# A change to a kernel

A Trainium2 kernel in raw Bass. Each change is traced through the code before it is run; then its result is given, and at the end why.

## The inputs

From the reference program:

~~~python
D_MODEL = 1024
BATCH = 1
SEQ = 128
DEPTH = 2
DEC_BATCH = 1
DEC_SEQ = 256
PAST_LEN = 128
GRID_W = 64
EPS = 1e-6
NEG_BIG = -1e30
ATTN_QBLK = 128
A_HEADS = 4
A_DIM = 32
ROPE_BASE = 10000.0
B_HEADS = 4
B_DK = 64
B_DV = 64
B_CHUNK = 32
C_HEADS = 4
C_DIM = 64
NA_WIN_H = 8
NA_WIN_W = 16
NA_QW = 16
NA_KW = NA_QW + NA_WIN_W
D_GROUPS = 4
D_GROUP_DIM = 64
A_W = A_HEADS * 2 * A_DIM
B_KW = B_HEADS * B_DK
B_VW = B_HEADS * B_DV
C_W = C_HEADS * C_DIM
D_W = D_GROUPS * D_GROUP_DIM
MIX_W = A_W + B_VW + C_W + D_W
PROJ_SPLITS = (A_W, A_W, A_W, B_KW, B_KW, B_KW, B_VW, B_VW, C_W, C_W, C_W, D_W)
PROJ_W = 3 * A_W + 3 * B_KW + 2 * B_VW + 3 * C_W + D_W
N_EXPERTS = 16
N_GROUPS = 4
TOP_K = 2
D_EXPERT = 512
kernel_name = "hybrid_dit_prefix_step"
_drawn_inputs = setup_inputs
def setup_inputs(seed: int = 0) -> dict:
    key = jax.random.key(seed)
    ks = jax.random.split(key, 26)
    f32 = jnp.float32
    nrm = lambda k, shape, s: jax.random.normal(k, shape, f32) * s
    return {
        "x_prompt": nrm(ks[0], (BATCH, SEQ, D_MODEL), 1.0),
        "x_sample": nrm(ks[1], (DEC_BATCH, DEC_SEQ, D_MODEL), 1.0),
        "cache_diff_k": nrm(ks[2], (DEC_BATCH, DEPTH, A_HEADS, PAST_LEN, 2 * A_DIM), 1.0),
        "cache_diff_v": nrm(ks[3], (DEC_BATCH, DEPTH, A_HEADS, PAST_LEN, 2 * A_DIM), 1.0),
        "cache_na_k": nrm(ks[4], (DEC_BATCH, DEPTH, C_HEADS, PAST_LEN, C_DIM), 1.0),
        "cache_na_v": nrm(ks[5], (DEC_BATCH, DEPTH, C_HEADS, PAST_LEN, C_DIM), 1.0),
        "state_hgrn": nrm(ks[6], (DEC_BATCH, DEPTH, 2, B_HEADS, B_DK, B_DV), 0.5),
        "c": nrm(ks[7], (DEC_BATCH, D_MODEL), 1.0),
        "c_ctx": nrm(ks[8], (D_MODEL,), 1.0),
        "norm1_g": 1.0 + nrm(ks[9], (DEPTH, D_MODEL), 0.05),
        "norm2_g": 1.0 + nrm(ks[10], (DEPTH, D_MODEL), 0.05),
        "ada_w": nrm(ks[11], (DEPTH, D_MODEL, 6 * D_MODEL), 0.5 * D_MODEL ** -0.5),
        "ada_b": nrm(ks[12], (DEPTH, 6 * D_MODEL), 0.02),
        "w_in": nrm(ks[13], (DEPTH, D_MODEL, PROJ_W), D_MODEL ** -0.5),
        "w_out": nrm(ks[14], (DEPTH, MIX_W, D_MODEL), MIX_W ** -0.5),
        "diff_lambda": nrm(ks[15], (DEPTH, 4, A_DIM), 0.1),
        "diff_subln_g": 1.0 + nrm(ks[16], (DEPTH, 2 * A_DIM), 0.05),
        "hgrn_lb_logits": nrm(ks[17], (DEPTH, 2, B_KW), 0.5),
        "hgrn_norm_g": 1.0 + nrm(ks[18], (DEPTH, B_DV), 0.05),
        "na_rpb": nrm(ks[19], (DEPTH, C_HEADS, 2 * NA_WIN_H - 1, 2 * NA_WIN_W - 1), 0.5),
        "router_w": nrm(ks[20], (D_MODEL, N_EXPERTS), D_MODEL ** -0.5),
        "router_b": nrm(ks[21], (N_EXPERTS,), 0.01),
        "moe_w_gate": nrm(ks[22], (DEPTH, N_EXPERTS, D_MODEL, D_EXPERT), D_MODEL ** -0.5),
        "moe_w_up": nrm(ks[23], (DEPTH, N_EXPERTS, D_MODEL, D_EXPERT), D_MODEL ** -0.5),
        "moe_w_down": nrm(ks[24], (DEPTH, N_EXPERTS, D_EXPERT, D_MODEL), D_EXPERT ** -0.5),
        "final_norm_g": 1.0 + nrm(ks[25], (D_MODEL,), 0.05),
    }
def setup_inputs(seed=0):
    import zlib
    import numpy as np
    out = dict(_drawn_inputs(seed))
    spreads = {}
    factors = {'state_hgrn': 8.0, 'hgrn_norm_g': 4.049}
    for name, (base, spread) in spreads.items():
        noise = np.random.default_rng([zlib.crc32(name.encode()), seed]).standard_normal(out[name].shape)
        drawn = base * np.exp(spread * noise) if base else spread * noise
        out[name] = __import__('jax').numpy.asarray(drawn.astype(out[name].dtype))
    for name, factor in factors.items():
        out[name] = (out[name] * factor).astype(out[name].dtype)
    return out
~~~

## The kernel

This version passes the check below. Parts that the changes do not touch are left out, as marked.

~~~python
import math
from contextlib import ExitStack
import numpy as np
import concourse.bass as bass
from concourse import mybir
F32 = mybir.dt.float32
U32 = mybir.dt.uint32
ALU = mybir.AluOpType
ACT = mybir.ActivationFunctionType
AX = mybir.AxisListType.X
P = 128
D = 1024
KC = D // P
L = 2
NT = 3
T = NT * P
# ... lines 17 to 20 left out
NE = 16
FE = 512
FC = FE // P
BANKS = 8
# ... lines 25 to 37 left out
EXP_PER_BODY = 4
CAP = 96
SMALL = 64
FIXED = 2
CAPS = [CAP, CAP, SMALL, CAP] + [SMALL, CAP, SMALL, CAP] * 2 + [SMALL] * 4
RANKS = NE - FIXED
NLARGE = CAPS[FIXED:].count(CAP)
RANK_OF = [CAPS[FIXED:at].count(CAPS[at]) + (0 if CAPS[at] == CAP else NLARGE) for at in range(FIXED, NE)]
MAXOV = 9
QT = 32
NOWHERE = 1 << 20
EMPTY = 1024
EJOBS = ["xt0", "xt1", "zt", "a", "dn0", "dn1", "u"]
NBODY = NE // EXP_PER_BODY
LATE = 2
assert sorted(RANK_OF) == list(range(RANKS)) and RANK_OF[-LATE:] == list(range(RANKS - LATE, RANKS))
LARGE_ONLY = ("u", "dn1")
def uses_before(kind, e):
    if kind == "small":
        return sum(c == SMALL for c in CAPS[:e])
    return sum(c == CAP for c in CAPS[:e]) if kind in LARGE_ONLY else e
def use_of(kind, i, es):
    if isinstance(i, int):
        return uses_before(kind, i * EXP_PER_BODY + es)
    per_body = uses_before(kind, 2 * EXP_PER_BODY) - uses_before(kind, EXP_PER_BODY)
    return i * per_body + (uses_before(kind, EXP_PER_BODY + es) - per_body)
def cap_of(i, es):
    return CAPS[i * EXP_PER_BODY + es] if isinstance(i, int) else CAPS[EXP_PER_BODY + es]
# ... lines 66 to 109 left out
    kind = what[0]
    if kind in ("cq", "ck", "cvdu"):
# ... lines 112 to 151 left out
        for job in layer_jobs(l):
# ... lines 153 to 160 left out
        for b, kind in enumerate(EJOBS):
# ... lines 162 to 166 left out
        for n_cm, kind in enumerate(("xt0", "xt1", "a", "u", "zt", "dn0")):
# ... lines 168 to 171 left out
def hybrid_step(nc, x_prompt, x_sample, cache_diff_k, cache_diff_v, cache_na_k, cache_na_v, state_hgrn, ada_w, ada_b,
# ... lines 173 to 176 left out
    with ExitStack() as ctx:
        def sb(name, shape, dt=F32):
            return ctx.enter_context(nc.sbuf_tensor(name, shape, dt))
        def sem(name):
            return ctx.enter_context(nc.semaphore(name))
# ... lines 182 to 184 left out
        gate = sb("gate", [P, 2, D])
        big = sb("big", [P, 7168])
        dbuf = sb("dbuf", [P, 2 * DCOLS])
        bbuf = sb("bbuf", [P, 3852])
# ... lines 189 to 200 left out
        lst = sb("lst", [P, NE, 4], U32)
        lsto = sb("lsto", [P, 4], U32)
# ... lines 203 to 208 left out
        ps = ctx.enter_context(nc.psum_tensor("ps", [P, BANKS, 512], F32))
        def carve(buf, at, *shape):
            names = "abcde"[:len(shape)]
            v = buf[:, at:at + int(np.prod(shape))]
            if len(shape) == 1:
                return v
            return v.rearrange(f"p ({' '.join(names)}) -> p {' '.join(names)}", **dict(zip(names, shape)))
# ... lines 216 to 226 left out
        ckT = carve(big, NT * PTOK + HP * T, HP, 4 * P)
        xn = carve(big, 0, NT, D)
        htok = carve(big, 0, NT, D)
        xov = carve(big, 0, D)
        ybuf = carve(big, NT * D, 2, D)
        sS = carve(big, NT * D + 2 * D, FE)
        zb = carve(big, NT * D + 2 * D + FE, FE)
        sU = carve(big, NT * D + 2 * D + 2 * FE, FE)
        def by_chunk(v):
            return v.rearrange("p (c q) -> p q c", c=FC)
        def in_rows(v):
            return v.rearrange("p (q c) -> p q c", c=FC)
        def hidden_half(t, b):
            return htok[:, t, :].rearrange("p (k q a) -> p q k a", k=KC, q=KC)[:, 4 * b:4 * b + 4]
        def by_row(v):
            return v.rearrange("p (q a k) -> p q k a", q=4, k=KC)
# ... lines 243 to 248 stand in the diff
        C2 = carve(bbuf, 3 * HP * T, HP, NT, 258)
        inplace = carve(bbuf, 20 * P, 2 * NT, CAP)
        record = carve(bbuf, 20 * P + 2 * NT * CAP, 2 * NT, 3, NE)
        moved_lists = carve(bbuf, 0, RANKS, 3, RANKS)
        lists = carve(bbuf, 3 * RANKS * RANKS, 3 * NE)
        picked = carve(bbuf, 3 * RANKS * RANKS + 3 * NE, RANKS, 3)
# ... lines 255 to 277 left out
        rows = rtmp[:, :]
# ... lines 279 to 329 left out
        def rtr(*shape):
            v = carve(attT[:, :, :].rearrange("p a b -> p (a b)"), rtr_at[0], *shape)
            rtr_at[0] += int(np.prod(shape))
            return v
# ... lines 334 to 337 left out
        logit, score, selv = rtr(NT, NE), rtr(NT, NE), rtr(NT, NE)
        eqv, oh1, oh2, rest, slotc = (rtr(NT * 4, 4) for _ in range(5))
        both, tmp3 = strided(oh1, 0, [NT * NE, 2], [NE, NT], [1, NE]), rtr(2, NT, NE)
        slotf = rtr(NT, 2)
        place6, kept = rtr(2 * NT), rtr(2 * NT)
        tokf = rtr(NT)
        posn, selm = rtr(NT, NE), rtr(NT, NE)
        cnt, novv, pin, pexc, ex2 = (rtr(NE) for _ in range(5))
        above_at = rtr_at[0]
        above = rtr(RANKS, RANKS)
        perm_at = rtr_at[0]
        perm = rtr(RANKS, RANKS)
        mat, mat2 = (carve(attT[:, :, :].rearrange("p a b -> p (a b)"), at, MAXOV, NE) for at in (above_at, perm_at))
        key, erank, over, order, is_late = rtr(RANKS), rtr(NE), rtr(NE), rtr(RANKS), rtr(NE)
        oeid, orow = rtr(MAXOV), rtr(MAXOV)
        m1, m2, gsc, gsel = (rtr(NT * 4) for _ in range(4))
# ... lines 354 to 359 stand in the diff
        d_x, d_const, d_par, d_row, d_out = (sem(n) for n in ("x_landed", "consts_landed", "params_landed", "rows_landed", "outputs_stored"))
        d_st, d_y = sem("scan_states_stored"), sem("y_stored")
        d_tabs, d_nk = sem("masks_and_records_landed"), sem("new_keys_stored")
# ... lines 363 to 378 stand in the diff
        skew = nc.dram_tensor("skew_rows", (L * H * RPB_H, GRID_W, RPER), F32, kind="Internal").ap()
        d_cache, d_state, d_bias, d_fin = (sem(n) for n in ("cache_landed", "state_landed", "bias_landed", "final_gain_landed"))
        ch_dve, ch_act, ch_pool = (sem(n) for n in ("vector_step", "scalar_step", "pool_step"))
        s_expc, s_sc, s_lbl, s_lbe = (sem(n) for n in ("exp_c_ready", "silu_c_ready", "init_exponents_ready", "init_exps_ready"))
        s_ss, s_xn = (sem(n) for n in ("sumsq_ready", "xnorm_ready"))
        s_mod, s_e, s_f, s_lf = (sem(n) for n in ("modulation_ready", "exp_z_ready", "forget_ready", "log_forget_ready"))
        s_diff, s_dec, s_X = (sem(n) for n in ("exponents_ready", "decays_ready", "operands_ready"))
        s_rope, s_bias, s_mx, s_pr, s_w = (sem(n) for n in ("rope_done", "bias_masked", "neg_max_ready", "c_latent_probs_ready", "weights_ready"))
        s_pss, s_psd, s_post = (sem(n) for n in ("sub_meansq_ready", "sub_deviations_ready", "subnorm_ready"))
        s_rows, s_half, s_up = sem("modulation_blocks_read"), sem("up_halves_copied"), sem("up_halves_added")
        s_yh = sem("result_halves_copied")
        s_diag, s_sq, s_rstd = sem("gate_diagonals_ready"), sem("head_squares_ready"), sem("head_rstd_ready")
        s_x, s_rl, s_re, s_y = (sem(n) for n in ("residual_done", "logits_ready", "router_exp_ready", "result_ready"))
        def bank(job, i=0):
            b, nth = place[job]
            return b, nth + i
        def begin(pe, job, i=0):
# ... lines 396 to 401 left out
        def ready(eng, job, i=0):
            b, nth = bank(job, i)
            eng.wait_ge(full[b], nth)
            return ps[:, b, :]
        def moved(eng, job, i=0):
            b, nth = bank(job, i)
            eng.wait_ge(free[b], nth)
        def release(eng, ins, job, i=0):
            b, nth = bank(job, i)
            ins.then_inc(free[b], 1)
            eng.wait_ge(free[b], nth)
# ... lines 413 to 418 left out
        def block_read(sp, blk):
            if blk[0] == "ada":
                sp.wait_ge(s_rows, MOD_ORDER.index(blk[1:]) + 1)
# ... lines 422 to 443 left out
        def product_of(l, i, es):
            kind = "u" if cap_of(i, es) == CAP else "a"
            return (kind, l), use_of(kind, i, es)
        def queue_place(kind, e):
            return next(q for q in range(3 * NE) if queued(q) == (kind, e))
        def exponents(eng, step, l, u):
            t, hp = UNITS[u]
            c2, out = C2[:, hp, t, :], dec[u % 2]
            for n, m in enumerate(LEVELS):
# ... lines 453 to 455 left out
                step(eng.tensor_tensor(strided(out, n * 2 * P + P + m, [-P, 2], [M, nb], [1, m]), right, ref, ALU.subtract))
                step(eng.tensor_tensor(strided(out, n * 2 * P, [P, 2], [M, nb], [1, m]), ref, left, ALU.subtract))
            at = NLEV * 2 * P
            step(eng.tensor_copy(out[:, at:at + P], c2[:, 1:129]))
            step(eng.tensor_copy(out[:, at + 3 * P:at + 4 * P], c2[:, 129:257]))
            step(eng.tensor_scalar(out[:, at + P:at + 2 * P], c2[:, 129:257], -1.0, c2[:, 257:258], ALU.mult, ALU.add))
# ... lines 462 to 469 stand in the diff
        def stored(eng, l, i, c):
            n = 16 * ((NE - LATE) // 2 * l + c // 2)
            if isinstance(i, int):
                if n + 16 * (EXP_PER_BODY // 2) * i > 0:
                    eng.wait_ge(d_sc[c % 2], n + 16 * (EXP_PER_BODY // 2) * i)
            else:
                eng.wait_ge(d_sc[c % 2], i * (16 * (EXP_PER_BODY // 2)) + n)
        block = ctx.enter_context(nc.Block())
        @block.sync
        def _(sp):
            sp.dma_start(par[:, :], params).then_inc(d_par, 16)
            def overflow_weights(l):
                o_ = ov[l]
                sp.wait_ge(s_nov, l + 1)
                n_ov = sp.value_load(ovt[0:1, 0:1], min_val=0, max_val=MAXOV)
                with sp.If(n_ov > 0):
                    for q in range(3, ESLOTS):
                        blk = ("expert", l, q)
                        sp.wait_ge(landed[SLOT_OF[blk]], 16 * NTH[blk])
                    sp.wait_ge(o_["table_ready"], 1)
                    with sp.Fori(0, n_ov) as r:
# ... lines 491 to 495 left out
                        sp.wait_ge(o_["tensor"], 4 * r + 4)
                        sp.sem_inc(sync_passed, 1)
# ... lines 498 to 500 left out
            def expert_block(l, j, landed_):
                kind_, e_ = queued(j)
                view, kc = {"a": (moe_w_gate, KC), "u": (moe_w_up, KC), "dn1": (moe_w_down, FC)}[kind_]
                if e_ >= FIXED:
                    if (l, e_) not in held:
                        if e_ == FIXED:
                            sp.wait_ge(s_order, l + 1)
# ... lines 508 to 511 left out
            for l in range(L):
                for i_n, blk in enumerate(ISSUE[l]):
# ... lines 514 to 522 left out
                    elif kind == "expert":
                        if j == HELD[l]:
                            sp.wait_ge(d_g[0], 16 * (NE // 2 * l + 1))
                        if j < ESLOTS and n >= SLOTS - 1:
                            if n == SLOTS + 1:
                                ready(sp, ("wo", l, 1, NT - 1))
                            else:
                                ready(sp, ("ao", l, len(ATT) - 1))
                                ready(sp, ("bo", l, NT - 1))
# ... lines 532 to 534 left out
                    else:
                        src = (w_in if kind == "win" else w_out)[l, :, j * 512:(j + 1) * 512]
                        sp.dma_start(slot_of(n).rearrange("p (k n) -> p k n", k=KC),
                                     src.rearrange("(k p) n -> p k n", p=P)).then_inc(landed[n], 16)
                moved(sp, ("lst", l))
                sp.wait_ge(s_late, l + 1)
                for s in range(2):
                    for b in range(2):
                        moved(sp, ("gbc", l, 1, s, b))
                for b in range(2):
# ... lines 545 to 551 stand in the diff
            sp.wait_ge(d_y, 16 * NT)
            sp.wait_ge(d_out, 16 * 3 * L)
            sp.wait_ge(d_nk, 16 * L)
        @block.gpsimd
        def _(pool):
            n_pool = [0]
            def step(ins):
                n_pool[0] += 1
                ins.then_inc(ch_pool, 1)
                pool.wait_ge(ch_pool, n_pool[0])
# ... lines 562 to 572 left out
            for l in range(L):
# ... lines 574 to 602 left out
                pool.engine_nop().then_inc(s_rope, 1)
                if l == 0:
                    for rows_, src in ((yrow[0:2 * P], x_prompt[0]), (yrow[2 * P:2 * T], x_sample[0])):
                        pool.dma_start(rows_.rearrange("(p k) d -> p k d", k=2),
                                       src.unsqueeze(1).broadcast_to([src.shape[0], 2, D])).then_inc(d_init, 16)
# ... lines 608 to 661 left out
                def gather(e):
                    cap = CAPS[e]
# ... lines 664 to 671 left out
                with pool.If(n_ov > 0):
                    pool.dma_start(table.rearrange("(p r) w -> p (r w)", p=P), slots0[:, 0:4 * NE * NT]).then_inc(o_["table_cleared"], 16)
                    pool.wait_ge(o_["table_cleared"], 16)
                    pool.wait_ge(o_["slots_ready"], 1)
                    for t in range(NT):
                        for k in range(2):
                            pool.indirect_dma_start(table, bass.IndirectOffsetOnAxis(slotu[:, t, k:k + 1], 0), pay[:, t, k, :],
                                                    None).then_inc(o_["slots_scattered"], 16)
                    pool.wait_ge(o_["slots_scattered"], 16 * 2 * NT)
                    pool.wait_ge(o_["table_ready"], 1)
                    with pool.Fori(0, n_ov) as r:
                        row = pool.value_load(ovt[0:1, bass.ds(r + (1 + MAXOV), 1)], min_val=0, max_val=(NE - 1) * T + 3 * CAP)
                        pool.dma_start(lsto[0:CAP, :], table[bass.ds(row, CAP)]).then_inc(o_["list_landed"], 16)
                        pool.wait_ge(o_["list_landed"], 16 * r + 16)
                        pool.sem_inc(pool_passed, 1)
                        pool.indirect_dma_start(xov[0:CAP, :], None, hrow, bass.IndirectOffsetOnAxis(lsto[0:CAP, 0:1], 0)).then_inc(o_["gathered"], 16)
                        pool.wait_ge(o_["vector"], 4 * r + 4)
                        pool.sem_inc(pool_passed, 1)
                        pool.indirect_dma_start(yrow, bass.IndirectOffsetOnAxis(lsto[0:CAP, 1:2], 0), ybuf[0:CAP, 0, :], None,
                                                bounds_check=2 * T - 1, oob_is_err=False).then_inc(o_["stored"], 16)
                        pool.wait_ge(o_["stored"], 16 * r + 16)
                        pool.sem_inc(pool_passed, 1)
                for e in range(NE + 1):
                    if e + 2 < NE:
                        ready(pool, ("xt1", l), e)
                        if e + 2 == FIXED:
                            pool.wait_ge(s_perm, l + 1)
                        gather(e + 2)
                    if l == 0 and e == 1:
# ... lines 701 to 716 stand in the diff
        @block.scalar
        def _(act):
            n_act = [0]
            def step(ins):
                n_act[0] += 1
                ins.then_inc(ch_act, 1)
                act.wait_ge(ch_act, n_act[0])
            def apart(ins):
                n_act[0] += 1
                ins.then_inc(ch_act, 1)
            def settled():
                act.wait_ge(ch_act, n_act[0])
            def squares_of(n, t):
                if n:
                    act.wait_ge(s_x, NT * (n - 1) + t + 1)
                elif t == 0:
# ... lines 733 to 735 left out
                act.activation(rs[:, t:t + 1], ss[:, t:t + 1], ACT.Sqrt, scale=1.0 / D, bias=eps).then_inc(s_ss, 1)
# ... lines 737 to 747 left out
            def rows_out(q, rows=rows):
                if q:
                    ready(act, ("mod", q - 1))
                act.wait_ge(s_rows, 4 * (q + 1))
                act.activation(rows, ps[:, MOD_BANK, :], ACT.Copy).then_inc(free[MOD_BANK], 1)
# ... lines 753 to 787 left out
            act.activation(e1, par_c, ACT.Exp, scale=-1.0).then_inc(s_expc, 1)
            for l in range(L):
# ... lines 790 to 800 left out
                act.activation(E, Z, ACT.Exp, scale=-1.0).then_inc(s_e, 1)
# ... lines 802 to 839 left out
                def attend(i):
                    if i < len(ATT):
# ... lines 842 to 849 left out
                        else:
                            scale = 32 ** -0.5 if m == "A" else 64 ** -0.5
# ... lines 852 to 915 left out
                act.activation(score, logit, ACT.Exp, scale=-1.0).then_inc(s_re, 1)
# ... lines 917 to 922 left out
                def expert(i, es, first=False, last=False, next_=True):
                    e = i * EXP_PER_BODY + es
                    if not last:
                        p = ready(act, ("a", l), e)
                        if not first:
                            moved(act, *product_of(l, i, es - 1))
                        if cap_of(i, es) == CAP:
                            act.activation(by_chunk(sS)[0:CAP], in_rows(p)[0:CAP], ACT.Silu)
                            release(act, act.activation(by_chunk(sU)[2 * QT:CAP], in_rows(p)[CAP:P], ACT.Copy), ("a", l), e)
                        else:
                            act.activation(by_chunk(sS)[0:SMALL], in_rows(p)[SMALL:P], ACT.Silu).then_inc(s_silu, 1)
                    if not first and (last or next_):
                        p, cap = ready(act, ("zt", l), e - 1), cap_of(i, es - 1)
                        release(act, act.activation(last_products if last else products_turned(cap), turned_rows(p, cap), ACT.Copy), ("zt", l), e - 1)
                    if next_:
                        turned_out(e + 1, (es + 1) % 2, cap_of(i, es + 1))
# ... lines 939 to 961 stand in the diff
                with act.If(n_ov > 0):
                    with act.Fori(0, n_ov) as r:
                        act.wait_ge(o_["tensor"], 4 * r + 2)
                        act.activation(sS[0:CAP], ps[0:CAP, 2, :], ACT.Silu).then_inc(o_["scalar"], 1)
                        act.wait_ge(o_["stored"], 16 * r + 16)
                if AHEAD[l]:
                    rows_out(group(*AHEAD[l][-1]), rows2)
                turned_out(0, 0, CAPS[0])
                for e in range(EXP_PER_BODY):
                    expert(0, e, first=(e == 0))
                with act.Fori(1, NBODY - 1) as i:
                    for e in range(EXP_PER_BODY):
                        expert(i, e)
                for e in range(EXP_PER_BODY):
                    expert(NBODY - 1, e, next_=(e < EXP_PER_BODY - 1))
# ... lines 977 to 979 left out
        def _(dve):
            n_dve = [0]
            def step(ins):
                n_dve[0] += 1
                ins.then_inc(ch_dve, 1)
                dve.wait_ge(ch_dve, n_dve[0])
            def apart(ins):
                n_dve[0] += 1
                ins.then_inc(ch_dve, 1)
            def settled():
                dve.wait_ge(ch_dve, n_dve[0])
# ... lines 991 to 1123 left out
            for l in range(L):
# ... lines 1125 to 1172 left out
                def attend(i):
                    if i < len(ATT):
# ... lines 1175 to 1187 left out
                        else:
                            nm = 2 if m == "A" else 1
                            scale = 32 ** -0.5 if m == "A" else 64 ** -0.5
# ... lines 1191 to 1194 left out
                            dve.tensor_scalar(nmx[:, i % 2, 0:nm], mx[:, i % 2, 0:nm], -scale, None, ALU.mult).then_inc(s_mx, 1)
# ... lines 1196 to 1221 left out
                def head_rstd(n):
# ... lines 1223 to 1225 left out
                    dve.engine_nop().then_inc(s_rstd, 1)
# ... lines 1227 to 1281 left out
                dve.engine_nop().then_inc(s_rl, 1)
# ... lines 1283 to 1330 left out
                dve.tensor_scalar(lst[0:CAP, 0:FIXED, 0], p[0:CAP, 0:FIXED], float(EMPTY), None, ALU.add).then_inc(s_lst, 1)
                release(dve, dve.tensor_copy(lists[0:CAP], p[0:CAP, 0:3 * NE]), ("lst", l))
# ... lines 1333 to 1339 left out
                step(dve.tensor_scalar(lst[0:CAP, 0:FIXED, 1], lists[0:CAP, NE:NE + FIXED], float(EMPTY), None, ALU.add))
                dve.tensor_copy(lst[0:CAP, 0:FIXED, 2].bitcast(F32), lists[0:CAP, 2 * NE:2 * NE + FIXED]).then_inc(s_lst, 1)
                def in_order():
# ... lines 1343 to 1347 left out
                    step(dve.tensor_tensor(moved_lists[0:CAP], strided(lists[0:CAP], FIXED, [0, RANKS], [NE, 3], [1, RANKS]),
                                           strided(perm[0:CAP], 0, [RANKS, RANKS], [0, 3], [1, RANKS]), ALU.mult))
                    step(dve.tensor_reduce(picked[0:CAP], moved_lists[0:CAP], AX, ALU.add))
                    step(dve.tensor_scalar(lst[0:CAP, FIXED:NE, 0:2], picked[0:CAP, :, 0:2], float(EMPTY), None, ALU.add))
                    dve.tensor_copy(lst[0:CAP, FIXED:NE, 2].bitcast(F32), picked[0:CAP, :, 2]).then_inc(s_perm, 1)
                    dve.wait_ge(s_perm, l + 1)
# ... lines 1354 to 1359 stand in the diff
                        turned_out(e + 1, (es + 1) % 2, cap_of(i, es + 1))
                    else:
                        p, cap = ready(dve, ("zt", l), e - 1), cap_of(i, es - 1)
                        release(dve, dve.tensor_copy(products_turned(cap), turned_rows(p, cap)), ("zt", l), e - 1)
                    if cap_of(i, es) == SMALL:
                        p = ready(dve, ("a", l), e)
                        dve.wait_ge(s_silu, use_of("small", i, es) + uses_before("small", NE) * l + 1)
                        ready(dve, ("zt", l), e - 1)
                        out, silu = (v.rearrange("p (c q) -> p c q", c=FC)[0:SMALL] for v in (zb, sS))
                        release(dve, dve.scalar_tensor_tensor(out=out, in0=silu, scalar=gate_of(e)[0:SMALL], in1=p.rearrange("p (q c) -> p c q", c=FC)[0:SMALL],
                                                              op0=ALU.mult, op1=ALU.mult), ("a", l), e)
                    else:
                        n_u = use_of("u", i, es)
                        p = ready(dve, ("u", l), n_u)
                        dve.wait_ge(s_half, n_u + uses_before("u", NE) * l + 1)
                        dve.tensor_tensor(sU.rearrange("p (c q) -> p c q", c=FC)[0:2 * QT], sU.rearrange("p (c q) -> p c q", c=FC)[0:2 * QT],
                                          p.rearrange("p (q c) -> p c q", c=FC)[0:2 * QT], ALU.add).then_inc(s_up, 1)
                        dve.wait_ge(s_up, n_u + uses_before("u", NE) * l + 1)
# ... lines 1378 to 1391 stand in the diff
                with dve.If(n_ov > 0):
                    n_own = [0]
                    def own(ins):
                        n_own[0] += 1
                        ins.then_inc(o_["vector_step"], 1)
                        dve.wait_ge(o_["vector_step"], n_own[0])
# ... lines 1398 to 1402 left out
                    dve.tensor_copy(slotu[:, :, :], slotf).then_inc(o_["slots_ready"], 1)
                    own(dve.tensor_tensor(pexc, pin, novv, ALU.subtract))
# ... lines 1405 to 1420 left out
                    dve.tensor_copy(ovt[0:1, 1 + MAXOV:1 + 2 * MAXOV], orow[0:1, :]).then_inc(o_["table_ready"], 1)
                    dve.wait_ge(o_["slots_ready"], 1)
                    dve.wait_ge(o_["table_ready"], 1)
                    with dve.Fori(0, n_ov) as r:
                        def sub(ins, n):
                            ins.then_inc(o_["vector"], 1)
                            dve.wait_ge(o_["vector"], 4 * r + n)
                        dve.wait_ge(o_["tensor"], 4 * r + 1)
                        sub(dve.tensor_copy(hTg[:, 0, :, :].rearrange("p (a b) c -> p a (b c)", a=2), ps[:, 0:2, 0:4 * CAP]), 1)
                        dve.wait_ge(o_["tensor"], 4 * r + 2)
                        dve.wait_ge(o_["scalar"], r + 1)
                        sub(dve.scalar_tensor_tensor(out=by_chunk(zb)[0:CAP], in0=in_rows(sS)[0:CAP], scalar=lsto[0:CAP, 2:3].bitcast(F32),
                                                     in1=in_rows(ps[:, 3, :])[0:CAP],
# ... lines 1434 to 1445 stand in the diff
                step(dve.tensor_tensor(tmp3, both, is_late.unsqueeze(1).unsqueeze(1).broadcast_to([P, 2, NT, NE]), ALU.mult))
                step(dve.tensor_reduce(kept, tmp3.rearrange("p k t e -> p (k t) e"), AX, ALU.add))
                step(dve.scalar_tensor_tensor(out=kept, in0=place6, scalar=float(CAPS[-1]), in1=kept, op0=ALU.is_lt, op1=ALU.mult))
                dve.tensor_scalar(kept, kept, -1.0, 1.0, ALU.mult, ALU.add).then_inc(s_late, 1)
                for j in range(LATE):
                    for t in range(NT):
                        apart(dve.tensor_scalar(tokf[SMALL * j:SMALL * (j + 1), t:t + 1], lst[0:SMALL, NE - LATE + j, 0:1],
                                                -float(P * t), None, ALU.add))
                settled()
                step(dve.tensor_tensor(late, places.unsqueeze(1).broadcast_to([P, NT, P]), tokf.unsqueeze(2).broadcast_to([P, NT, P]),
                                       ALU.is_equal))
                for e in range(EXP_PER_BODY):
                    expert(0, e, first=(e == 0))
# ... lines 1459 to 1493 stand in the diff
                        release(dve, dve.tensor_tensor(xs, xs, p, ALU.add), job)
                    dve.engine_nop().then_inc(s_x, 1)
# ... lines 1496 to 1511 stand in the diff
                    normalize(2 * l + 2, t)
        @block.tensor
        def _(pe):
            def slot(l, kind, j):
                blk = (kind, l, j)
                pe.wait_ge(landed[SLOT_OF[blk]], 16 * NTH[blk])
                return ring[:, SLOT_OF[blk], :].rearrange("p (k n) -> p k n", k=KC)
            def fill(ins, job, i=0):
                ins.then_inc(full[bank(job, i)[0]], 1)
# ... lines 1521 to 1524 left out
            def keep_running(n, b=MOD_BANK):
                for _ in range(n):
# ... lines 1527 to 1570 left out
            for l in range(L):
# ... lines 1572 to 1843 left out
                def turn_rows(i, es):
                    pe.wait_ge(d_g[es % 2], i * (16 * EXP_PER_BODY // 2) + 16 * (NE // 2 * l + es // 2 + 1))
# ... lines 1846 to 1849 left out
                def expert(i, es, first=False, last=False, next_=True):
# ... lines 1851 to 1903 left out
                    if not first and before_large:
                        n_dn = use_of("dn1", i, es - 1)
# ... lines 1906 to 1914 left out
                with pe.If(n_ov > 0):
# ... lines 1916 to 1919 left out
                    with pe.Fori(0, n_ov) as r:
# ... lines 1921 to 1929 left out
                        matmuls(ps[0:CAP, 3, :], [(hTg[:, 0, k, :], wu[:, k, :]) for k in range(KC)]).then_inc(o_["tensor"], 1)
# ... lines 1931 to 1935 left out
                        for b in range(2):
                            ins = matmuls(ps[0:CAP, 5 + b, :], [(zTg[:, f, :], wd[:, f, b * 512:(b + 1) * 512]) for f in range(FC)])
                        ins.then_inc(o_["tensor"], 1)
                        pe.wait_ge(o_["vector"], 4 * r + 4)
                    pe.wait_ge(o_["blocks_again"], 48)
# ... lines 1941 to 1944 left out
                    mod_turn(group(*AHEAD[l][-1]), rows2)
                for e in range(EXP_PER_BODY):
                    expert(0, e, first=(e == 0))
                with pe.Fori(1, NBODY - 1) as i:
                    for e in range(EXP_PER_BODY):
                        expert(i, e)
# ... lines 1951 to 1965 stand in the diff
    def dft(n):
        ang = 2 * np.pi * (np.outer(np.arange(n), np.arange(n)) % n) / n
        return np.cos(ang), np.sin(ang)
    parts = [np.eye(P)]
    c, s = dft(P)
    parts.append(np.concatenate([c, s], 1) / math.sqrt(P))
    c, s = dft(2 * P)
    parts.append((np.concatenate([c, s], 1) / math.sqrt(2 * P)).reshape(2, P, 512).transpose(1, 0, 2))
    c, s = dft(64)
    parts += [np.kron(np.eye(2), c) / 8.0, -np.kron(np.eye(2), s) / 8.0]
# ... lines 1976 to 1979 left out
    parts.append(np.repeat(cos, 2, -1).reshape(2, P, 32).transpose(1, 0, 2))
# ... lines 1981 to 1987 left out
    parts.append(np.tile(np.array([4.0, 3.0, 2.0, 1.0]), (P, 1)))
    parts.append(np.triu(np.ones((P, P)), 1))
    parts += [np.tile(v.astype(np.float64), (P, 1)) for v in (np.arange(NE), np.arange(NE) * T, np.arange(MAXOV))]
    parts.append((np.arange(P)[:, None] % 32 == np.arange(NE)[None]).astype(np.float64))
    parts.append(np.full((P, 1), EPS))
    parts.append(np.tile(np.arange(P, dtype=np.float64), (P, 1)))
    token = np.arange(T).reshape(NT, P)
    parts.append(np.stack([np.stack([token - EMPTY, 2 * token + k - EMPTY], -1) for k in range(2)]).transpose(2, 0, 1, 3))
    parts.append(np.tile(np.array(RANK_OF, np.float64), (P, 1)))
# ... lines 1997 to 2041 left out
~~~

## The check

Each version is built for the chip and then run in the instruction-level simulator with its race detector on. The run must end, and the outputs must be finite and agree with the reference within bounds. A version can fail by a data race, a semaphore race, a deadlock, NaN or inf, wrong values, a read of memory that it has not written, or a refusal by the build. The simulator fills memory that was never written with NaN and refuses most reads of bytes that still belong to an earlier tile.

## Change 1, to the kernel above

~~~diff
--- before.py
+++ after.py
@@ -243,6 +243,7 @@
         yr = [carve(buf, 0, NT, D) for buf in (big, bbuf)]
         late = carve(bbuf, NT * D, NT, P)
         fin = ring[:, SLOTS - 1, 0:D]
+        gate_rows = [carve(bbuf, 2 * D, D), carve(big, 2 * NT * D, D)]
         junk = carve(big, 2 * NT * D, D)
         qT = carve(bbuf, 0, HP, T)
         kT = carve(bbuf, HP * T, 2, HP, T)
@@ -354,6 +355,7 @@
         gm = rtr(NT)
         den = rtr(NT)
         gates = rtr(NT, NE)
+        sample_row, sample_half = rtr(NE), rtr(NE)
         full = [sem(f"bank{b}_filled") for b in range(BANKS)]
         free = [sem(f"bank{b}_read_out") for b in range(BANKS)]
         landed = [sem(f"slot{s}_landed") for s in range(ESLOTS)]
@@ -363,16 +365,16 @@
         d_skew = sem("skew_rows_written")
         d_hrow = sem("hidden_rows_stored")
         s_inpl, s_lst = sem("slot_columns_ready"), sem("slot_lists_ready")
-        d_yr = [sem(f"expert_rows_landed{t}") for t in range(NT)]
+        d_yr = [[sem(f"expert_rows_landed{t}_{k}") for k in range(2)] for t in range(NT)]
         d_g = [sem(f"gathered{i}") for i in range(2)]
         d_sc = [sem(f"expert_rows_stored{i}") for i in range(2)]
         s_sel, s_nov = (sem(n) for n in ("choices_ready", "overflow_count_ready"))
         s_order, s_perm, s_silu = (sem(n) for n in ("expert_order_ready", "ordered_lists_ready", "small_silu_ready"))
-        s_late, s_kept, d_init = sem("late_rows_known"), sem("rows_of_kept_picks"), sem("expert_rows_first_written")
-        s_fold, s_sum, s_px = sem("late_rows_gated"), sem("picks_summed"), sem("picks_added_to_residual")
+        s_late, d_init = sem("late_rows_known"), sem("expert_rows_first_written")
+        s_fold, s_rows_out, s_roots = sem("late_rows_gated"), sem("expert_rows_gated"), sem("inverse_roots_ready")
         sync_passed, pool_passed = sem("sync_passed"), sem("pool_passed")
         ov = [{k: sem(f"ov{l}_{k}") for k in ("weights_landed", "tensor", "vector", "scalar", "list_landed", "gathered", "stored",
-                                        "table_cleared", "slots_scattered", "blocks_again", "slots_ready", "table_ready", "vector_step")} for l in range(L)]
+                                        "table_cleared", "slots_scattered", "blocks_again", "slots_ready", "table_ready", "vector_step", "gate_step")} for l in range(L)]
         table = nc.dram_tensor("slot_table", (NE * T, 4), U32, kind="Internal").ap()
         hrow = nc.dram_tensor("hidden_rows", (T, D), F32, kind="Internal").ap()
         yrow = nc.dram_tensor("expert_rows", (2 * T, D), F32, kind="Internal").ap()
@@ -462,8 +464,6 @@
             step(eng.tensor_scalar(out[:, at + 2 * P:at + 3 * P], c2[:, 1:129], -1.0, c2[:, 128:129], ALU.mult, ALU.add))
             eng.tensor_copy(out[:, at + 4 * P:at + 4 * P + 2], strided(c2, 128, [129, 2])).then_inc(s_diff, 1)
             eng.wait_ge(s_diff, l * len(UNITS) + u + 1)
-        def late_rows(s):
-            return ybuf[:, s, :]
         def gate_of(e):
             at = slice(e, e + 1) if isinstance(e, int) else bass.ds(e, 1)
             return lst[:, at, 2].bitcast(F32)
@@ -545,7 +545,7 @@
                     sp.wait_ge(d_sc[b], 16 * ((NE - LATE) // 2) * (l + 1))
                 for t in range(NT):
                     for k in range(2):
-                        sp.dma_start(yr[k][:, t, :], yrow.rearrange("(t p k) d -> t k p d", t=NT, k=2)[t, k]).then_inc(d_yr[t], 16)
+                        sp.dma_start(yr[k][:, t, :], yrow.rearrange("(t p k) d -> t k p d", t=NT, k=2)[t, k]).then_inc(d_yr[t][k], 16)
             for t in range(NT):
                 sp.wait_ge(s_y, t + 1)
                 sp.dma_start(y_sample[0, (t - 1) * P:t * P] if t else y_prompt[0], xn[:, t, :]).then_inc(d_y, 16)
@@ -701,16 +701,9 @@
                         pool.wait_ge(d_init, 32)
                     if 0 < e <= NE - LATE:
                         cap = CAPS[e - 1]
-                        moved(pool, ("dn0", l), e - 1)
-                        if cap == CAP:
-                            moved(pool, ("dn1", l), uses_before("dn1", e - 1))
+                        pool.wait_ge(s_rows_out, (NE - 1) * l + e)
                         pool.indirect_dma_start(yrow, bass.IndirectOffsetOnAxis(lst[0:cap, e - 1, 1:2], 0), ybuf[0:cap, (e - 1) % 2, :], None,
                                                 bounds_check=2 * T - 1, oob_is_err=False).then_inc(d_sc[(e - 1) % 2], 16)
-                for t in range(NT - 1):
-                    y = yr[0][:, t, :]
-                    pool.wait_ge(s_sum, NT * l + t + 1)
-                    step(pool.tensor_tensor(y, y, gate[:, min(t, 1), :], ALU.mult))
-                    pool.tensor_tensor(x[:, t, :], x[:, t, :], y, ALU.add).then_inc(s_px, 1)
                 if l == L - 1:
                     pool.dma_start(fin, final_norm_g.partition_broadcast(P)).then_inc(d_fin, 16)
             pool.wait_ge(d_st, 16 * HP * 2 * L)
@@ -939,23 +932,13 @@
                     if not last and cap_of(i, es) == CAP:
                         p = ready(act, ("u", l), use_of("u", i, es))
                         act.activation(by_chunk(sU)[0:2 * QT], in_rows(p)[2 * QT:P], ACT.Copy).then_inc(s_half, 1)
-                    if not first and next_:
+                    if not first and next_ and cap_of(i, es - 1) == CAP:
                         p = ready(act, ("dn0", l), e - 1)
                         stored(act, l, i, es - 1)
-                        if cap_of(i, es - 1) == CAP:
-                            act.activation(ybuf[0:CAP, (es - 1) % 2, 0:512], p[0:CAP], ACT.Copy)
-                            release(act, act.activation(ybuf[2 * QT:CAP, (es - 1) % 2, 512:1024], p[CAP:P], ACT.Copy), ("dn0", l), e - 1)
-                        else:
-                            act.activation(ybuf[0:SMALL, (es - 1) % 2, 0:512], p[0:SMALL], ACT.Copy)
-                            release(act, act.activation(ybuf[0:SMALL, (es - 1) % 2, 512:1024], p[SMALL:P], ACT.Copy), ("dn0", l), e - 1)
+                        act.activation(ybuf[0:CAP, (es - 1) % 2, 0:512], p[0:CAP], ACT.Copy)
+                        release(act, act.activation(ybuf[2 * QT:CAP, (es - 1) % 2, 512:1024], p[CAP:P], ACT.Copy), ("dn0", l), e - 1)
                     if last:
                         act.activation(rneg[:, 0, :], eps, ACT.Sqrt)
-                        act.wait_ge(s_late, l + 1)
-                        for t in range(NT):
-                            first_picks(t)
-                def first_picks(t):
-                    act.wait_ge(d_yr[t], 32 * (l + 1))
-                    act.activation(yr[0][:, t, :], yr[0][:, t, :], ACT.Copy, scale=kept[:, t:t + 1]).then_inc(s_kept, 1)
                 o_ = ov[l]
                 act.wait_ge(s_nov, l + 1)
                 n_ov = act.value_load(ovt[0:1, 0:1], min_val=0, max_val=MAXOV)
@@ -1354,6 +1337,29 @@
                 def turned_out(e, at, cap):
                     p = ready(dve, ("xt0", l), e)
                     release(dve, dve.tensor_copy(rows_turned(at, cap)[:, 0:4, :], turned_rows(p, cap)), ("xt0", l), e)
+                def rows_out(i, es):
+                    e, cap, y = i * EXP_PER_BODY + es, cap_of(i, es), ybuf[:, es % 2, :]
+                    g = gate_rows[0]
+                    gate_rows_of(e, cap, g)
+                    n_out = e + (NE - 1) * l + 1
+                    if cap == CAP:
+                        n_dn = use_of("dn1", i, es)
+                        p = ready(dve, ("dn1", l), n_dn)
+                        stored(dve, l, i, es)
+                        half = y[0:2 * QT, 512:1024]
+                        dve.tensor_copy(half, p[2 * QT:P]).then_inc(s_yh, 1)
+                        dve.wait_ge(s_yh, n_dn + uses_before("dn1", NE) * l + 1)
+                        release(dve, dve.tensor_tensor(half, half, p[0:2 * QT], ALU.add), ("dn1", l), n_dn)
+                        moved(dve, ("dn0", l), e)
+                        dve.tensor_tensor(y[0:CAP], y[0:CAP], g[0:CAP], ALU.mult).then_inc(s_rows_out, 1)
+                    else:
+                        p = ready(dve, ("dn0", l), e)
+                        stored(dve, l, i, es)
+                        apart(dve.tensor_tensor(y[0:SMALL, 0:512], p[0:SMALL], g[0:SMALL, 0:512], ALU.mult))
+                        release(dve, dve.tensor_tensor(y[0:SMALL, 512:D], p[SMALL:P], g[SMALL:P, 512:D], ALU.mult), ("dn0", l), e)
+                        settled()
+                        dve.engine_nop().then_inc(s_rows_out, 1)
+                    dve.wait_ge(s_rows_out, n_out)
                 def expert(i, es, first=False, next_=True):
                     e = i * EXP_PER_BODY + es
                     if next_:
@@ -1378,14 +1384,22 @@
                         moved(dve, ("a", l), e)
                         release(dve, dve.scalar_tensor_tensor(out=zb[0:CAP], in0=sS[0:CAP], scalar=gate_of(e)[0:CAP], in1=sU[0:CAP],
                                                               op0=ALU.mult, op1=ALU.mult), ("u", l), n_u)
-                    if not first and cap_of(i, es - 1) == CAP:
-                        n_dn = use_of("dn1", i, es - 1)
-                        p = ready(dve, ("dn1", l), n_dn)
-                        stored(dve, l, i, es - 1)
-                        half = ybuf[0:2 * QT, (es - 1) % 2, 512:1024]
-                        dve.tensor_copy(half, p[2 * QT:P]).then_inc(s_yh, 1)
-                        dve.wait_ge(s_yh, n_dn + uses_before("dn1", NE) * l + 1)
-                        release(dve, dve.tensor_tensor(half, half, p[0:2 * QT], ALU.add), ("dn1", l), n_dn)
+                    if not first and next_:
+                        rows_out(i, es - 1)
+                def gate_rows_of(e, cap, buf, rows_of_sample=None):
+                    for r, c in ((slice(0, CAP), slice(0, D)),) if cap == CAP else \
+                            ((slice(0, SMALL), slice(0, 512)), (slice(SMALL, P), slice(512, D))):
+                        if rows_of_sample is None:
+                            scalar = (sample_row if cap == CAP else sample_half)[r, slice(e, e + 1) if isinstance(e, int) else bass.ds(e, 1)]
+                        else:
+                            scalar = rows_of_sample[r]
+                        apart(dve.scalar_tensor_tensor(out=buf[r, c], in0=gate[r, 1, c], scalar=scalar, in1=gate[r, 0, c],
+                                                       op0=ALU.mult, op1=ALU.add))
+                    settled()
+                for s in range(2):
+                    for b in range(2):
+                        moved(dve, ("gbc", l, 1, s, b))
+                step(dve.tensor_tensor(gate[:, 1, :], gate[:, 1, :], gate[:, 0, :], ALU.subtract))
                 o_ = ov[l]
                 dve.wait_ge(s_nov, l + 1)
                 n_ov = dve.value_load(ovt[0:1, 0:1], min_val=0, max_val=MAXOV)
@@ -1434,12 +1448,22 @@
                                                      op0=ALU.mult, op1=ALU.mult), 2)
                         dve.wait_ge(o_["tensor"], 4 * r + 3)
                         sub(dve.tensor_copy(zTg.rearrange("p a b -> p (a b)"), ps[:, 4, 0:FC * CAP]), 3)
+                        own_row = dve.tensor_scalar(sample_row[0:CAP, 0:1], lsto[0:CAP, 0:1], float(P), None, ALU.is_ge)
+                        own_row.then_inc(o_["gate_step"], 1)
+                        dve.wait_ge(o_["gate_step"], 2 * r + 1)
+                        dve.scalar_tensor_tensor(out=gate_rows[0][0:CAP], in0=gate[0:CAP, 1, :], scalar=sample_row[0:CAP, 0:1],
+                                                 in1=gate[0:CAP, 0, :], op0=ALU.mult, op1=ALU.add).then_inc(o_["gate_step"], 1)
+                        dve.wait_ge(o_["gate_step"], 2 * r + 2)
                         dve.wait_ge(o_["tensor"], 4 * r + 4)
-                        sub(dve.tensor_copy(ybuf[0:CAP, 0, :], ps[0:CAP, 5:7, :].rearrange("p a b -> p (a b)")), 4)
+                        sub(dve.tensor_tensor(ybuf[0:CAP, 0, :], ps[0:CAP, 5:7, :].rearrange("p a b -> p (a b)"), gate_rows[0][0:CAP], ALU.mult), 4)
                         dve.wait_ge(o_["stored"], 16 * r + 16)
                 dve.wait_ge(s_lst, 2 * l + 2)
                 turned_out(0, 0, CAPS[0])
                 in_order()
+                apart(dve.tensor_scalar(sample_row[0:CAP], lst[0:CAP, :, 0], float(P), None, ALU.is_ge))
+                for r in (slice(0, SMALL), slice(SMALL, P)):
+                    apart(dve.tensor_scalar(sample_half[r], lst[0:SMALL, :, 0], float(P), None, ALU.is_ge))
+                settled()
                 if AHEAD[l]:
                     modulation(group(*AHEAD[l][-1]))
                 step(dve.tensor_scalar(is_late, erank, float(RANKS - LATE), None, ALU.is_ge))
@@ -1459,35 +1483,28 @@
                 with dve.Fori(1, NBODY - 1) as i:
                     for e in range(EXP_PER_BODY):
                         expert(i, e)
-                def summed(t):
-                    dve.wait_ge(s_kept, NT * l + t + 1)
-                    y = yr[0][:, t, :]
-                    dve.scalar_tensor_tensor(out=y, in0=yr[1][:, t, :], scalar=kept[:, NT + t:NT + t + 1], in1=y, op0=ALU.mult,
-                                             op1=ALU.add).then_inc(s_sum, 1)
-                    dve.wait_ge(s_sum, NT * l + t + 1)
-                def gated_rows(j):
+                def added(t, k):
+                    dve.wait_ge(d_yr[t][k], 16 * (l + 1))
+                    step(dve.scalar_tensor_tensor(out=x[:, t, :], in0=yr[k][:, t, :], scalar=kept[:, NT * k + t:NT * k + t + 1], in1=x[:, t, :],
+                                                  op0=ALU.mult, op1=ALU.add))
+                def late_rows(j):
                     job, n = (("dn0", l), NE - 2) if j == 0 else (("dnz", l), 0)
+                    gate_rows_of(NE - 2 + j, SMALL, gate_rows[1])
                     p, r = ready(dve, job, n), slice(SMALL * j, SMALL * (j + 1))
-                    for s in range(2):
-                        for b in range(2):
-                            h = slice(SMALL * b, SMALL * (b + 1))
-                            c = slice(512 * b, 512 * (b + 1))
-                            if j == 0 and b == 0:
-                                dve.wait_ge(d_sc[s], 16 * ((NE - LATE) // 2) * (l + 1))
-                            ins = dve.tensor_tensor(late_rows(s)[r, c], p[h], gate[h, s, c], ALU.mult)
-                            if 2 * s + b == 3:
-                                release(dve, ins, job, n)
-                            elif j == 0:
-                                step(ins)
-                            else:
-                                ins.then_inc(s_fold, 1)
-                def added(t):
-                    y = yr[0][:, t, :]
-                    step(dve.tensor_tensor(y, y, gate[:, min(t, 1), :], ALU.mult))
-                    step(dve.tensor_tensor(x[:, t, :], x[:, t, :], y, ALU.add))
+                    if j == 0:
+                        dve.wait_ge(d_sc[0], 16 * ((NE - LATE) // 2) * (l + 1))
+                    for b in range(2):
+                        h, c = slice(SMALL * b, SMALL * (b + 1)), slice(512 * b, 512 * (b + 1))
+                        ins = dve.tensor_tensor(ybuf[r, 0, c], p[h], gate_rows[1][h, c], ALU.mult)
+                        if b == 1:
+                            release(dve, ins, job, n)
+                        elif j == 0:
+                            apart(ins)
+                        else:
+                            ins.then_inc(s_fold, 1)
+                    if j == 0:
+                        settled()
                 def completed(t):
-                    if t < NT - 1:
-                        dve.wait_ge(s_px, (NT - 1) * l + t + 1)
                     for b in range(2):
                         job, xs = ("cm", l, t, b), x[:, t, b * 512:(b + 1) * 512]
                         p = ready(dve, job)
@@ -1496,16 +1513,15 @@
                     dve.wait_ge(s_x, NT * (2 * l + 1) + t + 1)
                 for e in range(EXP_PER_BODY):
                     expert(NBODY - 1, e, next_=(e < EXP_PER_BODY - 1))
-                for s in range(2):
-                    for b in range(2):
-                        moved(dve, ("gbc", l, 1, s, b))
-                gated_rows(0)
-                summed(0)
-                gated_rows(1)
-                summed(1)
+                late_rows(0)
+                added(0, 0)
+                added(0, 1)
+                late_rows(1)
+                added(1, 0)
+                added(1, 1)
                 completed(0)
-                summed(2)
-                added(2)
+                added(2, 0)
+                added(2, 1)
                 completed(1)
                 completed(2)
                 for t in range(NT):
@@ -1951,15 +1967,14 @@
                 for e in range(EXP_PER_BODY):
                     expert(NBODY - 1, e, next_=(e < EXP_PER_BODY - 1))
                 expert(NBODY, 0, last=True, next_=False)
+                pe.wait_ge(s_fold, l + 1)
                 for t in range(NT):
                     for b in range(2):
-                        job, s = ("cm", l, t, b), min(t, 1)
+                        job = ("cm", l, t, b)
                         p = begin(pe, job)
-                        if t == 0 or (t, b) == (1, 0):
-                            pe.wait_ge(s_fold, 3 * l + 2 * s + b + 1)
-                        if (t, b) == (1, 1):
+                        if (t, b) == (0, 1):
                             moved(pe, ("dnz", l))
-                        fill(pe.matmul(p, late[:, t, :], late_rows(s)[:, b * 512:(b + 1) * 512], start=True, stop=True), job)
+                        fill(pe.matmul(p, late[:, t, :], ybuf[:, 0, b * 512:(b + 1) * 512], start=True, stop=True), job)
                 if l < L - 1:
                     keep_running(9)
 def constants():
~~~

### Trace

1. Hunks in the diff's order.
- `gate_rows`: two [P, 1024] views, `bbuf` columns 2048-3071 and `big` 6144-7167.
- `sample_row`, `sample_half`: 16 columns each in the router scratch inside `attT`.
- Semaphores: `d_yr` becomes [t][k]; `s_rows_out`, `s_roots`, `gate_step` are added; `s_kept`, `s_sum`, `s_px` go.
- `late_rows(s)` view removed; SP increments `d_yr[t][k]`.
- Pool: the store waits on `s_rows_out`; the pool gating loop goes.
- Scalar: the `dn0` copy stays for CAP experts only; `first_picks` goes.
- Vector: `rows_out`, `gate_rows_of`, `gate[:,1] -= gate[:,0]`, overflow gating, sample masks, `late_rows(j)`, `added(t, k)`.
- Tensor: one `s_fold` wait per layer; `cm` reads `ybuf[:, 0]`.

2. Space and overlap. `bbuf` has 3852 columns. `gate_rows[0]` ends at 3072, where `late` starts. It covers part of `inplace` (2560-3135), but that feeds the list product, and the vector engine has already waited `ready(..., ("lst", l))`. It also covers `yr[1][:, 2, :]`. SP loads that only after all of `d_sc`, which follows the stores, which follow `s_rows_out`, incremented after the last read of `g`. That closes. `gate_rows[1]` ends exactly at 7168 and overlaps `sU` (6144-6655), last used by expert 11, because experts 12-15 are SMALL. Closed.

3. Arithmetic. Is `gate0 + flag * (gate1 - gate0)` the old `gate[:, min(t, 1), :]`? Tokens 0-127 are tile 0 and `is_ge` 128 marks the rest, so yes. Both picks of a token carry the same gate, so gating before the scatter is equivalent. `sample_half` fills partitions 0-63 and 64-127 from the same 64 list rows, matching the SMALL layout of `p`. Operands of `gate_rows_of` share start partitions. Legal.

4. `moved(dve, ("gbc", l, 1, s, b))` now comes before the overflow block. Can it hang? The issuing and copying lines are left out. The printed scalar expert code has no `gbc` copy, and nothing printed shows a cycle.

5. Indices in the loop. At `es - 1 = -1`, i = 1: e = 3, `cap_of` gives CAPS[3] = CAP, and `use_of("dn1", 1, -1)` = 2 + (2 - 2) = 2, correct for the third large expert. `stored` in layer 0 waits `d_sc[1]` at 32 - 16 = 16, the store of expert 1. Correct. For a large expert `moved(dve, ("dn0", l), e)` follows the scalar release. Closed.

6. The ordering inside `gate_rows_of`. It does `apart(dve.scalar_tensor_tensor(out=buf[r, c], ...))` and then `settled()`. These are `n_dve[0] += 1; ins.then_inc(ch_dve, 1)` and `dve.wait_ge(ch_dve, n_dve[0])`. `n_dve` is a Python counter, advanced once while the body is built. Is this helper called inside a runtime loop? `with dve.Fori(1, NBODY - 1) as i` calls `expert(i, e)`, which calls `rows_out(i, es - 1)`, which calls `gate_rows_of`. The loop runs i = 1 and i = 2 from one built body, and `i` is not an int there, as `use_of` and `stored` assume.

7. Counts. Let `ch_dve` be N at loop entry. One body contains rows_out for two large experts (one gate op each) and two small ones (two gate ops plus one `apart` product each): 1 + 3 + 1 + 3 = 8 increments.
- Trip i = 1 (experts 3, 4, 5, 6): waits for N+1, N+3, N+4 and so on; each matches its own increments. Correct.
- Trip i = 2 (experts 7, 8, 9, 10): the semaphore already stands at N+8, and the waits are again at most N+8. All pass whether or not the instructions they should cover are complete.

The other waits in the loop are computed from `i` (`n_out`, `n_dn`, `stored`), and the overflow loop uses `gate_step` with `2 * r + 1`. Only the `ch_dve` waits are constant.

8. Does another wait cover the same access on trip 2? For large expert 7, the gate op is followed by `tensor_copy(half, ...)`, whose `s_yh` is waited, then by a released add, so a later completion is seen before the multiply by `g`. That may cover it. For small expert 8, two gate ops write `g[0:64, 0:512]` and `g[64:128, 512:1024]`; then come `settled()` (stale), `ready` on the tensor engine's `dn0`, and `stored` on an older DMA. None of these waits on the gate ops. The next vector instruction reads `g[0:SMALL, 0:512]`. The Trainium skill's VectorE page says the DRAIN does not make a same-engine read-after-write safe and that a semaphore is needed. It also reports that one intervening op removed the stale read on silicon, but that is a measurement and not a wait. Nothing in the code orders write and read.

9. The damage continues after the loop. `ch_dve` is ahead of `n_dve` by 8, so experts 12 and 13 have the same stale `settled()`. Every later `step` is eight increments short of its own instruction. `added(0, 0)` writes `x[:, 0, :]` and `added(0, 1)` reads it back; between them stand a stale `step` wait and a DMA wait on `d_yr[0][1]`, which that write does not feed. This is a back-to-back dependency with no wait on the writer, still in layer 0.

10. `s_rows_out` count. Calls per layer: body 0 gives e = 0-2, the loop 3-10, the last body 11-13 (expert 15 has `next_=False`). That is 14 increments. The targets are `e + (NE - 1) * l + 1` on the vector engine and `(NE - 1) * l + e` on the pool. In layer 0 they are right, 1 to 14. In layer 1, expert 0 needs 16 while the value reaches 15. `late_rows` increments `s_fold`, not this semaphore. So the vector engine would wait for ever in layer 1.

11. Remaining places. `s_fold` is incremented once per layer, matching `l + 1`. The second column half is guarded by `moved(pe, ("dnz", l))`. The first half of rows 0-63 is settled (subject to step 9). The overflow block's `gate_step` is per layer and indexed by `r`. `s_roots` is unused and harmless.

12. Weighing. Two faults are certain from the printed code: unordered reads of `gate_rows[0]` and `x` in layer 0, and a wait for 16 with 15 increments in layer 1. The stale `ch_dve` waits are met first, at expert 8 of layer 0, before the hang is reached. The forecast is a data race, with the layer 1 deadlock as the alternative if same-engine order were accepted there.

Verdict before the run: it fails with a data race (chance of passing: 2 in 100).

### Result

The version failed with a data race.

~~~text
RaceCondition: Single-core race (core 0)
READ(bbuf) without proper synchronization with prior op WRITE(bbuf) which is DVE instruction #629, but this READ is only synchronized with DVE instructions through #628.
Prior Instruction I-4866 : DVE TensorScalarPtr out=[dt.float32@bbuf_set+2048:[[3852, 64], [1, 512]]] in=[dt.float32@gate_set+1024:[[2048, 64], [1, 512]], dt.float32@attT_set:R[DVE_tmp_4871][[1536, 64], [1, 1]], dt.float32@gate_set:[[2048, 64], [1, 512]]] op0=AluOpType.mult reverse0=False op1=AluOpType.add reverse1=False apply_transpose=False is_tensor_scalar_addr=False is_scalar_tensor_tensor=True is_tensor_tensor_scan=False negate_second_output=False  update:S[vector_step]++1
Current Instruction I-4883 : DVE TensorTensor wait:S[expert_rows_stored0]>=R[DVE_tmp_4822] out=[dt.float32@big_set+3072:[[7168, 64], [1, 512]]] in=[dt.float32@ps_set+2048:[[4096, 64], [1, 512]], dt.float32@bbuf_set+2048:[[3852, 64], [1, 512]]] op=AluOpType.mult  update:S[vector_step]++1
~~~

## Trying a fix

Steps 6 to 8 found this fault. DVE #629 (I-4866) is the first gate op of a SMALL expert, and I-4883 the product reading `bbuf` column 2048. Its `ch_dve` target is constant inside `Fori`. Step 10's count of 14 is mended too, and the pool waits on `s_fold` before the `fin` load.

~~~diff
--- before.py
+++ after.py
@@ -702,7 +702,8 @@
                     if 0 < e <= NE - LATE:
                         cap = CAPS[e - 1]
-                        pool.wait_ge(s_rows_out, (NE - 1) * l + e)
+                        pool.wait_ge(s_rows_out, (NE - LATE) * l + e)
                         pool.indirect_dma_start(yrow, bass.IndirectOffsetOnAxis(lst[0:cap, e - 1, 1:2], 0), ybuf[0:cap, (e - 1) % 2, :], None,
                                                 bounds_check=2 * T - 1, oob_is_err=False).then_inc(d_sc[(e - 1) % 2], 16)
+                pool.wait_ge(s_fold, l + 1)
                 if l == L - 1:
                     pool.dma_start(fin, final_norm_g.partition_broadcast(P)).then_inc(d_fin, 16)
@@ -1342,5 +1343,5 @@
                     g = gate_rows[0]
                     gate_rows_of(e, cap, g)
-                    n_out = e + (NE - 1) * l + 1
+                    n_out = e + (NE - LATE) * l + 1
                     if cap == CAP:
                         n_dn = use_of("dn1", i, es)
@@ -1356,7 +1357,6 @@
                         p = ready(dve, ("dn0", l), e)
                         stored(dve, l, i, es)
-                        apart(dve.tensor_tensor(y[0:SMALL, 0:512], p[0:SMALL], g[0:SMALL, 0:512], ALU.mult))
+                        dve.tensor_tensor(y[0:SMALL, 0:512], p[0:SMALL], g[0:SMALL, 0:512], ALU.mult)
                         release(dve, dve.tensor_tensor(y[0:SMALL, 512:D], p[SMALL:P], g[SMALL:P, 512:D], ALU.mult), ("dn0", l), e)
-                        settled()
                         dve.engine_nop().then_inc(s_rows_out, 1)
                     dve.wait_ge(s_rows_out, n_out)
@@ -1394,7 +1394,8 @@
                         else:
                             scalar = rows_of_sample[r]
-                        apart(dve.scalar_tensor_tensor(out=buf[r, c], in0=gate[r, 1, c], scalar=scalar, in1=gate[r, 0, c],
-                                                       op0=ALU.mult, op1=ALU.add))
-                    settled()
+                        ins = dve.scalar_tensor_tensor(out=buf[r, c], in0=gate[r, 1, c], scalar=scalar, in1=gate[r, 0, c],
+                                                       op0=ALU.mult, op1=ALU.add)
+                    ins.then_inc(s_roots, 1)
+                    dve.wait_ge(s_roots, e + NE * l + 1)
                 for s in range(2):
                     for b in range(2):
~~~

`s_roots` rises once per expert, 16 times a layer, so `e + NE * l + 1` is exact on every trip. The loop leaves `ch_dve` alone, which also mends `added`. Each last wait covers the earlier half on the same engine. `s_rows_out` now counts 14 per layer. The `s_fold` wait is a precaution for `fin`, which lies in a ring slot; whether the load needed it rests on left-out lines. Left-out code in layer 1 is the remaining risk. Chance of passing: 72 in 100.

The patched version passed the check.

The pass confirms the targets built from `e` on `s_roots` and the stride of 14 taken together; no hunk ran alone, and the patched version was not run on a chip. It cures the race: the reads wait on their writers on both trips. The `s_fold` wait on the pool guesses at left-out tensor and ring lines. In layer 0, where no `fin` load follows, it holds back the pool's layer 1 work and may order more than needed.

## Why change 1 failed

Where the body of a runtime loop only raises a semaphore, never lowering it, and waits on it, a target that accesses rely on must grow with the loop index, unless another wait or an explicit drain orders the same accesses. This follows from the code: a Python count is fixed when the body is built, while the semaphore keeps rising on each trip. Before the change the loop had no gate product and no `ch_dve` wait; the rows were gated after it.

Where a semaphore is only raised, a stride between layers must not exceed the increments per layer, and must equal them where accesses rely on the wait and no other wait or explicit drain orders them. By the code, 14 against 15 would leave layer 1 waiting for ever; no run showed that hang.

On the chip this pair is unclear. The Trainium skill's VectorE page says the DRAIN does not make a same-engine read-after-write safe, but measured that one intervening op removed the stale read, and the second gate product stands between.

The trace in hindsight. Steps 6 to 8 decided it, and they hold. The result bears out step 8 for a small expert: no other wait covers the pair. The large expert's pair, which step 8 left at "may cover it", is not the one reported.

Step 10's second fault holds on recount, 3 + 8 + 3 = 14 increments per layer, but no run reached it before the stride was mended. The later race of step 9 was not run either; the patched version leaves no `ch_dve` increment in the loop, so the excess of 8 is gone. Step 4 rested on left-out lines. The trace did not ask what else the removed `s_sum` waits had ordered, such as the `fin` load into `ring`.

To carry over. When a helper that waits on a build-time counter is called from a body under a runtime `Fori`, work out its wait target on the second trip and after the loop. If the body only raises the semaphore and never lowers it, either the target must grow by the increments per trip or another wait or an explicit drain must cover the same accesses, and a wait after the loop for a later increment must count the increments of every trip, unless another wait or an explicit drain covers the same accesses. Recount a new semaphore's increments per layer against the stride in its targets.
